# A change to a kernel

A Trainium2 kernel in raw Bass. Each change is traced through the code before it is run; then its result is given, and at the end why.

## The inputs

From the reference program:

~~~python
D_MODEL = 1024
BATCH = 1
SEQ = 128
DEPTH = 1
DEC_BATCH = 1
DEC_SEQ = 1024
PAST_LEN = 128
GRID_W = 64
D_FOURIER = 512
N_FOURIER_GROUPS = 8
FOURIER_GROUP = D_FOURIER // N_FOURIER_GROUPS
D_RWKV = D_MODEL - D_FOURIER
HEAD_SIZE = 64
N_RWKV_HEADS = D_RWKV // HEAD_SIZE
DECAY_LORA = 64
ICLR_LORA = 64
GATE_LORA = 128
D_RWKV_IN = 3 * D_RWKV + 2 * DECAY_LORA + 2 * ICLR_LORA + GATE_LORA
D_IN = D_FOURIER + D_RWKV_IN
D_FF = 2816
N_MOD = 9
RMS_EPS = 1e-6
GN_EPS = 64e-5
kernel_name = 'hybrid_fnet_rwkv7_diffusion_step'
_drawn_inputs = setup_inputs
def setup_inputs(seed: int = 0) -> dict:
    key = jax.random.key(seed)
    ks = jax.random.split(key, 32)
    f32 = jnp.float32
    def nrm(k, shape, s):
        return jax.random.normal(k, shape, f32) * s
    def unif(k, shape, lo, hi):
        return jax.random.uniform(k, shape, f32, lo, hi)
    L = DEPTH
    st_shape = (DEC_BATCH, DEPTH, N_RWKV_HEADS, HEAD_SIZE, HEAD_SIZE)
    return {
        'x_prompt': nrm(ks[0], (BATCH, SEQ, D_MODEL), 1.0),
        'x_sample': nrm(ks[1], (DEC_BATCH, DEC_SEQ, D_MODEL), 1.0),
        'state_fwd': nrm(ks[2], st_shape, 0.5),
        'state_bwd': nrm(ks[3], st_shape, 0.5),
        'c': nrm(ks[4], (DEC_BATCH, D_MODEL), 1.0),
        'c_ctx': nrm(ks[5], (D_MODEL,), 1.0),
        'w_mod': nrm(ks[6], (L, D_MODEL, N_MOD * D_MODEL), 0.5 * D_MODEL ** -0.5),
        'b_mod': nrm(ks[7], (L, N_MOD * D_MODEL), 0.02),
        'norm_g': 1.0 + nrm(ks[8], (L, 3, D_MODEL), 0.05),
        'ffn_w_gate': nrm(ks[9], (L, 2, D_MODEL, D_FF), D_MODEL ** -0.5),
        'ffn_w_up': nrm(ks[10], (L, 2, D_MODEL, D_FF), D_MODEL ** -0.5),
        'ffn_w_down': nrm(ks[11], (L, 2, D_FF, D_MODEL), D_FF ** -0.5),
        'w_in': nrm(ks[12], (L, D_MODEL, D_IN), D_MODEL ** -0.5),
        'shift_mu': unif(ks[13], (L, D_RWKV_IN), 0.2, 0.8),
        'decay_w0': unif(ks[14], (L, 2, D_RWKV), -6.0, -1.0),
        'decay_w2': nrm(ks[15], (L, 2, DECAY_LORA, D_RWKV), 0.5 * DECAY_LORA ** -0.5),
        'iclr_a0': nrm(ks[16], (L, 2, D_RWKV), 0.1),
        'iclr_a2': nrm(ks[17], (L, 2, ICLR_LORA, D_RWKV), 0.5 * ICLR_LORA ** -0.5),
        'gate_g2': nrm(ks[18], (L, GATE_LORA, D_RWKV), GATE_LORA ** -0.5),
        'k_k': 0.85 + nrm(ks[19], (L, D_RWKV), 0.05),
        'k_a': 1.0 + nrm(ks[20], (L, D_RWKV), 0.05),
        'r_k': nrm(ks[21], (L, D_RWKV), 0.1),
        'ln_x_w': 1.0 + nrm(ks[22], (L, D_RWKV), 0.05),
        'ln_x_b': nrm(ks[23], (L, D_RWKV), 0.02),
        'w_out': nrm(ks[24], (L, D_MODEL, D_MODEL), D_MODEL ** -0.5),
        'final_norm': 1.0 + nrm(ks[25], (D_MODEL,), 0.05),
    }
def setup_inputs(seed=0):
    import zlib
    import numpy as np
    out = dict(_drawn_inputs(seed))
    spreads = {}
    factors = {'state_fwd': 8.0, 'state_bwd': 8.0, 'ln_x_w': 8.0, 'ln_x_b': 34.479}
    for name, (base, spread) in spreads.items():
        noise = np.random.default_rng([zlib.crc32(name.encode()), seed]).standard_normal(out[name].shape)
        drawn = base * np.exp(spread * noise) if base else spread * noise
        out[name] = jnp.asarray(drawn.astype(out[name].dtype))
    for name, factor in factors.items():
        out[name] = (out[name] * factor).astype(out[name].dtype)
    return out
~~~

## The kernel

This version passes the check below. Parts that the changes do not touch are left out, as marked.

~~~python
from contextlib import ExitStack
from itertools import count
import numpy as np
import concourse.bass as bass
from concourse import mybir
ALU = mybir.AluOpType
ACT = mybir.ActivationFunctionType
F32 = mybir.dt.float32
F32R = mybir.dt.float32r
BF16 = mybir.dt.bfloat16
P = 128
D = 1024
# ... lines 13 to 17 left out
NC = 3
CW = T // NC
# ... lines 20 to 26 left out
HS = 64
NCH = T // HS
SCH = TS // HS
BI = 16
NZ = 15
DECAY = float(np.exp(-0.5))
RMS_EPS = 1e-6
GN_EPS = 64e-5
PRM = {}
for _name, _n in (("c", 8), ("c_ctx", 8), ("norm_g", 24), ("final_norm", 8), ("shift_mu", 15), ("w0", 8), ("a0", 8),
                  ("k_k", 4), ("k_a", 4), ("r_k", 4), ("ln_w", 4), ("ln_b", 4)):
    PRM[_name] = sum(n for _, n in PRM.values()), _n
NPRM = sum(n for _, n in PRM.values())
C_ID, C_MASK, C_ONE, C_BLK, C_CLS, C_OFF = 0, 128, 384, 512, 640, 644
# ... lines 41 to 63 left out
class Steps:
    def __init__(self, sem, names):
        self.sem, self.names, self.n = sem, list(names), 0
        self.count = {name: i + 1 for i, name in enumerate(self.names)}
        assert len(self.count) == len(self.names)
    def did(self, name, ins):
        assert self.names[self.n] == name, (self.names[self.n], name)
        self.n += 1
        ins.then_inc(self.sem, 1)
    def wait(self, eng, name):
        eng.wait_ge(self.sem, self.count[name])
# ... lines 75 to 77 left out
    def sem(self, name):
        s = self.ctx.enter_context(self.nc.semaphore(name))
        self.sems.append(s)
        return s
# ... lines 82 to 98 left out
def keep_clock(pe, sb, out, columns, n=1):
    for _ in range(n):
        pe.matmul(out[:, 0:columns], sb["cst"][:, C_ID:C_ID + P], sb["cst"][:, 0:columns], start=True, stop=True)
# ... lines 102 to 114 left out
        pe_t = Steps(pe_s, ["prm", "bias"] + [f"x{n}" for n in range(2 * NT)])
        dve_t = Steps(dve_s, ["prm", "bias"] + [f"x{n}" for n in range(0, 2 * NT, 2)])
        act_t = Steps(act_s, [f"x{n}" for n in range(1, 2 * NT, 2)])
# ... lines 118 to 163 left out
                dve_t.did("prm", dve.tensor_copy(sb["prm"][:, :], ps[:, 6, 0:NPRM]))
                pe_t.wait(dve, "bias")
                dve_t.did("bias", dve.tensor_copy(sb["bmod"][:, :], ps[:, 7, 0:NMOD * KD]))
# ... lines 167 to 179 left out
        turned, quad_copied, own, done = st.sem("turned"), st.sem("quad_copied"), st.sem("own"), st.sem("done")
# ... lines 181 to 241 left out
                steps = Steps(done, ["bias", "sc", "g", "h0", "h2"])
                steps.did("bias", dve.tensor_tensor(mod[:, :, :], mod[:, :, :],
                                                    sb["bmod"][:, :].unsqueeze(2).to_broadcast([P, NMOD * KD, 2]), ALU.add))
# ... lines 245 to 251 left out
                    last = dve.tensor_tensor(m, m, sb["prm"][:, at + i * KD:at + (i + 1) * KD].unsqueeze(2)
                                             .to_broadcast([P, KD, 2]), ALU.mult)
# ... lines 254 to 258 left out
        self.sb, self.i, self.h_hi, self.h_lo, self.inv, self.ps, self.stats, self.banks = \
            sb, i, h_hi, h_lo, inv, ps, stats, banks
        self.sq, self.nrm, self.acc = tmp
        self.final = h_lo is None
        self.pe_t = Steps(st.sem("norm_pe"), [f"{n}{c}" for c in range(NC) for n in ("sum", "wide")])
        self.act_t = Steps(st.sem("norm_act"), [
            *self.names("sq", 0, 0, KD), *self.names("sq", 1, 0, KD // 2), "sqrt0", *self.names("sq", 1, KD // 2, KD),
            *self.hi(0, 0, 3), "sqrt1", *self.hi(0, 3, KD),
            *[x for k in range(4) for x in (*self.names("sq", 2, 2 * k, 2 * k + 2), *self.hi(1, k, k + 1))],
            *self.hi(1, 4, 6), "sqrt2", *self.hi(1, 6, KD), *self.hi(2, 0, KD)])
        self.dve_t = Steps(st.sem("norm_dve"), [
            *self.names("acc", 0, 1, KD), *self.names("acc", 1, 1, KD // 2), "ms0", *self.names("acc", 1, KD // 2, KD),
            "inv0", "wide0", *self.chunk(0, 0, 2), "ms1", *self.chunk(0, 2, 4), "inv1", *self.chunk(0, 4, 5), "wide1",
            *self.chunk(0, 5, KD + 1),
            *[x for k in range(4) for x in (*self.names("acc", 2, max(1, 2 * k), 2 * k + 2), *self.chunk(1, k, k + 1))],
            *self.chunk(1, 4, 6), "ms2", *self.chunk(1, 6, 7), "inv2", *self.chunk(1, 7, 8), "wide2",
            *self.chunk(1, 8, KD + 1), *self.chunk(2, 0, KD + 1)])
    @staticmethod
    def names(name, c, first, last):
        return [f"{name}{c}_{k}" for k in range(first, last)]
# ... lines 279 to 322 left out
        inv = self.inv[:, c * NC:(c + 1) * NC]
# ... lines 324 to 354 left out
        cols = slice(c * NC, (c + 1) * NC)
# ... lines 356 to 358 left out
        inv = self.inv[:, c * NC:(c + 1) * NC]
# ... lines 360 to 365 left out
    def dve_head(self, dve):
        self.dve_sums(dve, 0, 1, KD)
        self.dve_sums(dve, 1, 1, KD // 2)
        self.dve_mean(dve, 0)
        self.dve_sums(dve, 1, KD // 2, KD)
        self.dve_inverse(dve, 0)
        self.dve_widen(dve, 0)
# ... lines 373 to 380 left out
        rstd, x = self.ps[:, self.banks[c], 0:CW], self.sb["x"]
# ... lines 382 to 410 left out
    G0, U0, G1, U1, D0, D1 = range(UNITS)
# ... lines 412 to 490 left out
                def split(g, u):
                    act.wait_ge(raw_in[u % RAW], (g * 2 + (u // RAW + 1)) * 16)
                    act.activation(w_hi[:, u, :], raw[:, u % RAW, :], ACT.Copy).then_inc(w_hi_s, 1)
# ... lines 494 to 529 left out
                def split(g, u):
                    dve.wait_ge(w_hi_s, g * UNITS + (u + 1))
                    dve.tensor_tensor(w_lo[:, u, :], raw[:, u % RAW, :], w_hi[:, u, :].bitcast(F32), ALU.subtract)\
                       .then_inc(w_lo_s, 1)
# ... lines 534 to 682 left out
                mt = Steps(mu_s, ["m0", "m1", "m2", "m3", "one", "up", "down"])
# ... lines 684 to 744 left out
        pe_t = Steps(st.sem("pe_s"), ["p0", "p1", "h"] + TOK + ["prompt", "mid"] + [f"{n}{j}" for j in range(NP) for n in "SC"])
        dve_t = Steps(st.sem("dve_s"), ["zero", "first", "e", "o"] + [n for n in TOK if n[0] == "e"] + ["mid"] +
                      [f"{n}{j}" for j in range(NP) for n in ("plus", "minus")])
        act_t = Steps(st.sem("act_s"), ["p0", "p1", "h"] + [n for n in TOK if n[0] == "o"] + ["prompt"] +
                      [f"S{j}" for j in range(NP)])
# ... lines 750 to 855 left out
        act_t = Steps(st.sem("act_s"), ["w0", "w1"] + [f"m{k}" for k in range(KD)] + [f"w{o}" for o in range(2, KD)])
        dve_t = Steps(st.sem("dve_s"), ["w0", "w1"] + [f"m{k}" for k in range(KD)] +
                      [n for o in range(KD) for n in [f"x{o}_{c}" for c in range(NC)] + [f"w{o + 2}"] * (o + 2 < KD)])
        pe_t = Steps(st.sem("pe_s"), [f"o{o}_{c}" for o in range(KD) for c in range(NC)])
# ... lines 860 to 939 left out
        self.reset = sbuf("reset", [P, T], BF16)
        self.w2, self.a2, self.g2 = sbuf("w2", [P, P]), sbuf("a2", [P, P]), sbuf("g2", [P, P])
        self.pp = sbuf("pp", [P, 10])
        self.pn = sbuf("pn", [P, 10])
        self.kk = sbuf("kk", [P, T])
        self.sq = sbuf("sq", [P, T])
        self.bonus = sbuf("bonus", [P, T])
        self.inv = sbuf("inv", [P, 2 * NT])
        self.rkv = sbuf("rkv", [P, 3, T])
        self.ar = sbuf("ar", [P, 2, 2, T])
        self.bk = sbuf("bk", [P, 2, NCH, 2, HS])
        self.gr = sbuf("gr", [P, 2, 2, NCH, 2 * HS])
        self.bt = sbuf("bt", [P, 2, NCH, P])
        self.sv = sbuf("sv", [P, 2, 2, NCH, HS])
        wt = sbuf("wt", [P, 2, 2, NCH, HS])
        self.work = sbuf("work", [P, 6144])
        self.pc = sbuf("pc", [P, 2, NCH])
        self.m = sbuf("m", [P, 2, 2, HS])
        self.mp = sbuf("mp", [P, 2, HS])
        self.m0 = sbuf("m0", [P, 2, HS])
        self.st = sbuf("st", [P, 2, HS])
# ... lines 961 to 964 left out
        self.sw, self.ai = [[w[:, n * T:(n + 1) * T] for n in (m, m + 1)] for m in (0, 2)]
        self.e1, self.e2 = [[g[:, n * T:(n + 1) * T] for n in (m, m + 1)] for m in (4, 6)]
def by_chunk(t):
    return t.rearrange("p (c n) -> p c n", c=NCH)
def reverse(t, d):
    return t[:, ::-1] if d else t
def head_sums(pe, sb, ps, x, tiles=range(NT)):
    for t in tiles:
        last = pe.matmul(ps[:, 2 * t:2 * t + 2], x[:, t * P:(t + 1) * P], sb["cst"][:, C_BLK:C_BLK + P:HS],
                         start=True, stop=True)
    return last
def spread(pe, sb, ps, wide, c):
    for t in range(NC):
        last = pe.matmul(ps[:, t * P:(t + 1) * P], wide[:, (c * NC + t) * P:(c * NC + t + 1) * P],
                         sb["cst"][:, C_ID:C_ID + P], start=True, stop=True)
    return last
# ... lines 981 to 992 stand in the diff
        self.io, self.sb, self.rw, self.zd, self.p, self.ps = io, sb, rw, zd, p, ps
# ... lines 994 to 1007 stand in the diff
        return self.rw.pn[:, PP[name]:PP[name] + 1]
    def sync(self, sp):
        rw, cols = self.rw, bass.ds(self.p * P, P)
        for n in (1, 0, 2):
            sp.dma_start(rw.rkv[:, n, :], self.zd[bass.ds(self.p + NP * n, 1), :, :].rearrange("a p t -> p (a t)"))\
              .then_inc(self.z_in[n], 16)
        for dst, name, sem in ((rw.w2, "decay_w2", self.w_in[0]), (rw.a2, "iclr_a2", self.w_in[1])):
            sp.dma_start(dst[:, :], self.io[name][0].rearrange("d i n -> (d i) n")[:, cols]).then_inc(sem, 16)
    def pe(self, pe, i):
        rw = self.rw
# ... lines 1018 to 1039 left out
    def act(self, act, i):
        rw, t = self.rw, self.act_t
        if i == 0:
            act.wait_ge(self.z_in[1], 16)
            self.dve_t.wait(act, "ka1")
            t.did("kraw", act.activation(rw.kk[:, :], rw.rkv[:, 1, :], ACT.Identity, scale=self.par("k_k")))
            t.wait(act, "kraw")
            t.did("sq", act.activation(rw.sq[:, :], rw.kk[:, :], ACT.Square))
        for name in self.act_names(i):
            if name == "sqrt":
# ... lines 1050 to 1109 stand in the diff
        lora_in, lora_s, ones = st.sem("lora_in"), st.sem("lora_s"), st.sem("ones")
        zeros, zeros_out = st.sem("zeros"), st.sem("zeros_out")
        prep = Prep(st, io, sb, rw, zd, 0, ps)
        with st.block() as block:
# ... lines 1114 to 1139 left out
            def _(dve):
                dve.memset(rw.reset[:, :], 1.0).then_inc(ones, 1)
# ... lines 1142 to 1149 stand in the diff
    inv = rw.mp[:, 0, 0:2 * NT]
    par = lambda n: rw.pp[:, PP[n]:PP[n] + 1]
    with Stage(nc) as st, nc.psum_tensor(fresh("p_ps"), [P, 8, 512], F32) as ps:
        lo, hi = ps[:, 0:3, 0:CW], ps[:, 3:6, 0:CW]
        pe_t = Steps(st.sem("pe_s"), ["mean", "gate", "var", "rstd"])
        dve_t = Steps(st.sem("dve_s"), ["y", "centre", "var", "inv", "wide", "norm", "bonus", "gate"])
        act_t = Steps(st.sem("act_s"), ["sq", "sqrt", "affine"])
# ... lines 1157 to 1200 left out
                dve_t.did("bonus", dve.tensor_tensor(y, y, rw.bonus[:, :], ALU.add))
                pe_t.wait(dve, "gate")
                dve_t.wait(dve, "bonus")
                dve_t.did("gate", dve.tensor_tensor(b3(y), hi, b3(y), ALU.mult))
# ... lines 1205 to 1208 left out
def rw_pair(nc, io, sb, rw, zd, md, nd, ud, utd, p, done, more):
    GC, NU = 3, 6
    NG, NB, LANES = NCH // GC, NCH // NU, 2 * 2 * NCH
    G1 = 2 * NG
    rows_of = [slice(HS * h, HS * h + HS) for h in range(2)]
    work, ident = rw.work, sb["cst"][:, C_ID:C_ID + P]
    rkv = rw.rkv[:, :, :].rearrange("p n t -> p (n t)")
# ... lines 1216 to 1223 left out
    at = rw.bk[:, :, :, 0, :]
    y, yb, rows = rw.y[:, :], work[:, 2 * T:3 * T], rw.kk[:, :]
    cols = lambda t, c: t[:, c * CW:(c + 1) * CW]
    norm_inv = rw.mp[:, 0, 0:2 * NT]
    par = lambda n: rw.pp[:, PP[n]:PP[n] + 1]
    order = [list(range(SCH, NCH)) + list(range(SCH)), list(range(NCH - 1, SCH - 1, -1)) + list(range(SCH - 1, -1, -1))]
    NPC = NCH - SCH
    SD = [(i, d) for i in range(NCH) for d in range(2)]
# ... lines 1232 to 1238 stand in the diff
    jobs += many("u", 0, 0, 2 * NB) + many("f", 1, 0, NB) + many("z", 1, 0, NB) + many("y", 0, 0, NB) + post("gate", NC)
    jobs += many("b", 1, 0, NG) + many("w", 1, 0, NB) + many("a", 1, 0, NB) + many("q", 1, 0, NB) + many("rkk", 0, 0, NC)
    jobs += many("x", 1, 0, NB) + many("u", 1, 0, 2 * NB) + many("y", 1, 0, NB)
    name = lambda k, d, n: f"{k}{d}_{n}"
    on_act = lambda k, d, n: k in ("n", "v", "s", "b", "a", "z", "f", "q", "y") or k == "u" and n % 2 == 0
# ... lines 1244 to 1261 stand in the diff
    act_names += act_of("u", 0) + act_of("f", 1) + act_of("z", 1) + names("affine", 0, 0, NC * done) + act_of("y", 0)
    act_names += act_of("b", 1) + act_of("a", 1) + act_of("q", 1) + act_of("u", 1) + act_of("y", 1)
    with Stage(nc) as st, nc.psum_tensor(fresh("g_ps"), [P, 8, 512], F32) as ps:
        pe_t = Steps(st.sem("pe_s"), [name(*job) for job in jobs])
        dve_t = Steps(st.sem("dve_s"), dve_names)
        act_t = Steps(st.sem("act_s"), act_names)
        pool_t = Steps(st.sem("pool_s"), ["zero", "one"])
        n_out, n_in, u_out, u_in, t_out, t_in = ([st.sem(f"{n}{d}") for d in range(2)]
# ... lines 1270 to 1280 stand in the diff
            if on_act(k, d, n):
# ... lines 1282 to 1284 left out
        with st.block() as block:
            @block.sync
            def _(sp):
# ... lines 1288 to 1318 left out
                if done:
                    pe_t.wait(sp, name("gate", 0, NC - 1))
                sp.dma_start(rw.g2[:, :], io["gate_g2"][0][:, bass.ds(p * P, P)]).then_inc(g_in, 16)
                if done:
                    dve_t.wait(sp, name("gate", 0, NC - 1))
                    sp.dma_start(md[bass.ds(p + (NP - 1), 1), :, :].rearrange("a p t -> p (a t)"), y).then_inc(y_out, 16)
                if more:
                    pe_t.wait(sp, name("x", 1, NB - 1))
                    dve_t.wait(sp, name("rkk", 0, NC - 1))
# ... lines 1328 to 1336 stand in the diff
                    sp.wait_ge(u_in[d], 16)
# ... lines 1338 to 1343 left out
            def _(pool):
                both = work[0:LANES, 2 * T + 1024:2 * T + 2048]
# ... lines 1346 to 1361 left out
            def _(pe):
# ... lines 1363 to 1368 left out
                def pair(k, d, q, count, one):
                    for j in range(count):
                        for h in range(2):
                            ins = one(ps[:, bank[k, d, 2 * q + h], :], rows_of[h], h, q * count + j, j)
                            if j == count - 1:
                                pe_t.did(name(k, d, 2 * q + h), ins)
                for n, (k, d, q) in enumerate(jobs):
# ... lines 1376 to 1437 left out
                    elif k == "y":
                        copied(pe, "x", d, q)
# ... lines 1440 to 1449 stand in the diff
                    elif k == "rstd":
                        dve_t.wait(pe, "wide")
# ... lines 1452 to 1455 left out
                for job in jobs[-8:]:
                    copied(pe, *job)
# ... lines 1458 to 1465 stand in the diff
                    spe_t.did(f"S{i}_{d}", last)
                def m_part(i, d):
# ... lines 1468 to 1500 stand in the diff
                six = out.rearrange("p (c n) -> p c n", c=NU)
                cs = slice(q * NU, (q + 1) * NU)
# ... lines 1503 to 1532 left out
            def _(dve):
                did = dve_t.did
                def ends(d):
                    act_t.wait(dve, f"P{d}")
                    did(f"pc{d}", dve.tensor_copy(rw.pc[:, d, :], rw.e1[d][:, 0 if d else HS - 1::HS]))
                def read(d):
                    start = slice(HS - 1, HS) if d else slice(0, 1)
                    here, before = (slice(0, HS - 1), slice(1, HS)) if d else (slice(1, HS), slice(0, HS - 1))
                    a, k = by_chunk(rw.ar[:, d, 0, :]), by_chunk(rw.kk[:, :])
                    did(f"first{d}", dve.tensor_copy(a[:, :, start], k[:, :, start]))
                    did(f"A{d}", dve.tensor_tensor(a[:, :, here], k[:, :, here], by_chunk(rw.e1[d])[:, :, before], ALU.mult))
                def write(d, n):
                    if n == 0:
                        act_t.wait(dve, f"iP{d}")
                    did(f"{'BK'[n]}{d}", dve.tensor_tensor(rw.bk[:, d, :, n, :], rw.bk[:, d, :, n, :], by_chunk(rw.e2[d]), ALU.mult))
                def receive(d):
                    did(f"R{d}", dve.tensor_tensor(rw.ar[:, d, 1, :], rw.rkv[:, 0, :], rw.e1[d], ALU.mult))
                def outside(d):
                    mask = sb["cst"][:, C_OFF + d * HS:C_OFF + (d + 1) * HS].unsqueeze(1).to_broadcast([P, NU, HS])
                    for q in range(NB):
                        act_t.wait(dve, name("n", d, q))
                        did(name("n", d, q), dve.tensor_tensor(
                            noff[d][:, q * NU:(q + 1) * NU, :],
                            ps[:, bank["n", d, q], 0:NU * HS].rearrange("p (c n) -> p c n", c=NU), mask, ALU.mult))
                def masked(d, q):
                    g, h = divmod(q, 2)
                    pe_t.wait(dve, name("g", d, q))
                    mask = sb["cst"][:, C_MASK + d * P:C_MASK + (d + 1) * P].unsqueeze(1).to_broadcast([P, GC, P])
                    did(name("g", d, q), dve.tensor_tensor(
                        rw.gr[:, d, h, g * GC:(g + 1) * GC, :],
                        ps[:, bank["g", d, q], 0:GC * P].rearrange("p (c n) -> p c n", c=GC), mask, ALU.mult))
                def invert(d, a, b):
                    for r in range(a, b):
# ... lines 1566 to 1573 left out
                        rows, cs = (slice(j + 1, BI), slice(0, j + 1)) if d else (slice(0, j), slice(j, BI))
# ... lines 1575 to 1583 left out
                def product(k, d):
                    for q in range(NB):
                        pe_t.wait(dve, name(k, d, q))
                        xs = x[d][:, q * NU:(q + 1) * NU, :]
                        did(name(k, d, q), dve.tensor_tensor(
                            xs, xs, ps[:, bank[k, d, q], 0:NU * HS].rearrange("p (c n) -> p c n", c=NU),
                            ALU.subtract if k == "w" else ALU.add))
# ... lines 1591 to 1617 stand in the diff
                receive(1)
                if done:
                    for c in range(NC):
                        did(name("mean", 0, c), dve.scalar_tensor_tensor(cols(y, c), out_of("mean", c), -1.0 / HS, cols(y, c),
                                                                         ALU.mult, ALU.add))
# ... lines 1623 to 1636 left out
                if done:
                    act_t.wait(dve, "sqrt")
                    did("inv", dve.reciprocal(norm_inv, norm_inv))
                    dve_t.wait(dve, "inv")
# ... lines 1641 to 1646 stand in the diff
                        act_t.wait(dve, name("affine", 0, c))
                        did(name("bonus", 0, c), dve.tensor_tensor(cols(y, c), cols(y, c), cols(rw.bonus, c), ALU.add))
                    for c in range(NC):
# ... lines 1650 to 1655 stand in the diff
                inner(1)
                if done:
                    act_t.wait(dve, name("affine", 0, NC - 1))
                did("pp", dve.tensor_copy(rw.pp[:, :], rw.pn[:, :]))
# ... lines 1660 to 1680 stand in the diff
                    for job in jobs:
                        if job[:2] == (k, d) and on_act(*job):
# ... lines 1683 to 1690 stand in the diff
                drain("s", 0)
# ... lines 1692 to 1695 left out
                if done:
                    for c in range(NC):
                        dve_t.wait(act, name("mean", 0, c))
# ... lines 1699 to 1706 left out
                if done:
                    for c in range(NC):
                        dve_t.wait(act, name("rstd", 0, c))
                        act_t.did(name("affine", 0, c), act.activation(cols(y, c), cols(y, c), ACT.Identity, bias=par("ln_b"),
                                                                       scale=par("ln_w")))
# ... lines 1712 to 1715 left out
                drain("u", 1)
# ... lines 1717 to 1736 stand in the diff
        nd, ud, utd = ([nc.dram_tensor(f"{n}_dram{d}", [P * T + HS], F32).ap() for d in range(2)] for n in ("n", "u", "ut"))
# ... lines 1738 to 1743 left out
def mixer(nc, io, sb, zd, md, xd):
    with nc.sbuf_tensor("mx_u", [P, NP, T], F32) as u:
        with nc.sbuf_tensor("h1_hi", [P, KD, T], F32R) as h_hi, nc.sbuf_tensor("h1_lo", [P, KD, T], F32R) as h_lo:
            project_stage(nc, io, sb, h_hi, h_lo, zd, u)
        fourier_stage(nc, io, sb, u, md, xd)
def out_stage(nc, io, sb, y):
    with Stage(nc) as st, nc.psum_tensor("ou_ps", [P, 8, 512], F32) as ps, nc.sbuf_tensor("ou_y", [P, 4, D], F32) as rows, \
            nc.sbuf_tensor("ou_n", [P, 3, T], F32) as tmp, nc.sbuf_tensor("ou_inv", [P, NT], F32) as inv:
# ... lines 1752 to 1795 left out
def program(nc, io, upto=99):
    with ExitStack() as ctx:
# ... lines 1798 to 1801 left out
        zd = nc.dram_tensor("z_dram", [NZ, P, T], F32).ap()
        md = nc.dram_tensor("mixed_dram", [KD, P, T], F32).ap()
        xd = nc.dram_tensor("x_dram", [KD, P, T], F32).ap()
        with nc.sbuf_tensor("x", [P, KD, T], F32) as x:
# ... lines 1806 to 1808 left out
            with nc.sbuf_tensor("h0_hi", [P, KD, T], F32R) as h_hi, nc.sbuf_tensor("h0_lo", [P, KD, T], F32R) as h_lo:
# ... lines 1810 to 1812 left out
        with nc.sbuf_tensor("x_again", [P, KD, T], F32) as x:
            sb["x"] = x
            output_stage(nc, io, sb, md, xd)
            if upto >= 3:
                with nc.sbuf_tensor("h2_hi", [P, KD, T], F32R) as h_hi, nc.sbuf_tensor("h2_lo", [P, KD, T], F32R) as h_lo:
# ... lines 1818 to 1836 left out
~~~

## The check

Each version is built for the chip and then run in the instruction-level simulator with its race detector on. The run must end, and the outputs must be finite and agree with the reference within bounds. A version can fail by a data race, a semaphore race, a deadlock, NaN or inf, wrong values, a read of memory that it has not written, or a refusal by the build. The simulator fills memory that was never written with NaN and refuses most reads of bytes that still belong to an earlier tile.

## Change 1, to the kernel above

~~~diff
--- before.py
+++ after.py
@@ -981,12 +981,14 @@
 def widen(eng, wide, inv):
     return eng.tensor_copy(wide.rearrange("p (u n) -> p u n", n=HS), inv[:, :].unsqueeze(2).to_broadcast([P, 2 * NT, HS]))
 PP = {n: i for i, n in enumerate(("w0_0", "w0_1", "a0_0", "a0_1", "k_k", "k_a", "r_k", "ln_w", "ln_b", "one_ka"))}
-PREP_PE = {1: ("ss_0", "a0_0"), 2: ("ss_1", "a0_1"), 3: ("ss_2", "a0_2"), 4: ("a1_0", ), 5: ("a1_1", ), 6: ("a1_2", ),
-           7: ("kk_0", ), 8: ("kk_1", ), 9: ("kk_2", ), 10: ("w0_0", ), 11: ("w0_1", ), 12: ("w0_2", ),
-           13: ("w1_0", ), 14: ("w1_1", ), 15: ("w1_2", )}
-PREP_ACT = {4: ("sqrt", ), 5: ("kda0", ), 7: ("kda1", )}
-PREP_DVE = {1: ("ss_0", ), 2: ("ss_1", ), 3: ("ss_2", ), 5: ("inv", "wide"), 6: ("kd0", ), 8: ("kk_0", "kd1"), 9: ("kk_1", ),
-            10: ("kk_2", ), 11: ("ak0", ), 12: ("ak1", ), 13: ("kds", ), 14: ("rkk", ), 15: ("scan0", ), 16: ("scan1", )}
+PREP_PE = {0: ("a0_0", ), 1: ("a0_1", ), 2: ("ss_0", "ss_1"), 3: ("ss_2", ), 4: ("a0_2", ), 5: ("w0_0", ), 6: ("w0_1", ),
+           7: ("kk_0", ), 8: ("kk_1", ), 9: ("kk_2", ), 10: ("w0_2", ), 11: ("a1_0", ), 12: ("a1_1", ), 13: ("a1_2", ),
+           14: ("w1_0", ), 15: ("w1_1", ), 16: ("w1_2", )}
+PREP_ACT = {2: ("kda0_0", ), 3: ("kda0_1", ), 4: ("sqrt", ), 6: ("kda0_2", ), 13: ("kda1_0", ), 14: ("kda1_1", ), 15: ("kda1_2", )}
+PREP_DVE = {3: (("ss_0", "ss_1"), ("kd0_0", )), 4: (("ss_2", ), ("kd0_1", )), 5: ((), ("inv", )), 6: (("wide", ), ()),
+            7: (("kd0_2", ), ("scan0_0", )), 8: (("kk_0", ), ("scan0_1", )), 9: (("kk_1", ), ()), 10: (("kk_2", ), ("ak0_0", )),
+            11: (("ak0_1", ), ("scan0_2", )), 12: (("ak0_2", ), ()), 13: (("ak1_0", ), ()), 14: (("kd1_0", ), ("ak1_1", )),
+            15: (("kd1_1", ), ("ak1_2", )), 16: (("kd1_2", ), ("scan1_0", )), 17: (("scan1_1", ), ("scan1_2", ))}
 class Prep:
     ITEMS = [name for i in sorted(PREP_PE) for name in PREP_PE[i]]
     def __init__(self, st, io, sb, rw, zd, p, ps):
@@ -994,14 +996,14 @@
         self.z_in, self.w_in = [st.sem(f"z_in{n}") for n in range(3)], [st.sem(f"w_in{n}") for n in range(2)]
         self.pe_t = Steps(st.sem("prep_pe"), self.ITEMS)
         self.act_t = Steps(st.sem("prep_act"), ["kraw", "sq"] + [x for i in range(NCH) for x in self.act_names(i)])
-        self.dve_t = Steps(st.sem("prep_dve"), ["pn", "ka1"] + [x for i in range(NCH) for x in self.dve_names(i)])
+        self.dve_t = Steps(st.sem("prep_dve"), ["pn", "ka1"] + [x for i in range(NCH) for slot in range(2) for x in self.dve_names(i, slot)])
     def items(self, i):
         return list(PREP_PE.get(i, ()))
     def act_names(self, i):
         out = [x for x in self.items(i) if x[0] in "wa"]
         return out + list(PREP_ACT.get(i, ()))
-    def dve_names(self, i):
-        return list(PREP_DVE.get(i, ()))
+    def dve_names(self, i, slot):
+        return list(PREP_DVE.get(i, ((), ()))[slot])
     def of(self, name):
         return (self.act_t if name[0] in "wa" else self.dve_t)
     def par(self, name):
@@ -1050,60 +1052,54 @@
                 self.dve_t.wait(act, "ss_2")
                 t.did(name, act.activation(rw.inv[:, :], rw.inv[:, :], ACT.Sqrt))
             elif name.startswith("kda"):
-                d = int(name[-1])
-                t.wait(act, f"a{d}_{NC - 1}")
-                t.did(name, act.activation(rw.bk[:, d, :, 1, :], by_chunk(rw.ai[d]), ACT.Identity, bias=self.par("one_ka"),
-                                           scale=self.par("k_a")))
+                d, c = int(name[3]), int(name[-1])
+                cs = slice(c * NCH // NC, (c + 1) * NCH // NC)
+                t.wait(act, f"a{d}_{c}")
+                t.did(name, act.activation(rw.bk[:, d, cs, 1, :], by_chunk(rw.ai[d])[:, cs], ACT.Identity,
+                                           bias=self.par("one_ka"), scale=self.par("k_a")))
             else:
                 d, c = int(name[1]), int(name[-1])
                 self.pe_t.wait(act, name)
                 dst = (rw.sw if name[0] == "w" else rw.ai)[d]
                 t.did(name, act.activation(dst[:, c * CW:(c + 1) * CW], self.ps[:, self.ITEMS.index(name) % 2, 0:CW],
                                            ACT.Sigmoid, bias=self.par(f"{name[0]}0_{d}")))
-    def dve(self, dve, i):
+    def dve_head(self, dve):
+        at, t = PRM["w0"][0], self.dve_t
+        t.did("pn", dve.tensor_copy(
+            self.rw.pn[:, 0:9].unsqueeze(2),
+            self.sb["prm"][:, at:at + 36].rearrange("p (n f) -> p n f", f=4)[:, :, bass.ds(self.p, 1)]))
+        t.wait(dve, "pn")
+        t.did("ka1", dve.tensor_scalar(self.par("one_ka"), self.par("k_a"), -1.0, 1.0, ALU.mult, ALU.add))
+    def dve(self, dve, i, slot):
         rw, t = self.rw, self.dve_t
-        if i == 0:
-            at = PRM["w0"][0]
-            t.did("pn", dve.tensor_copy(
-                rw.pn[:, 0:9].unsqueeze(2),
-                self.sb["prm"][:, at:at + 36].rearrange("p (n f) -> p n f", f=4)[:, :, bass.ds(self.p, 1)]))
-            t.wait(dve, "pn")
-            t.did("ka1", dve.tensor_scalar(self.par("one_ka"), self.par("k_a"), -1.0, 1.0, ALU.mult, ALU.add))
-        for name in self.dve_names(i):
-            d = int(name[-1]) if name[-1].isdigit() else None
-            if name.startswith("ss"):
+        for name in self.dve_names(i, slot):
+            kind, c = name.split("_") if "_" in name else (name, "0")
+            c, d = int(c), int(kind[-1]) if kind[-1].isdigit() else None
+            cols, cs = slice(c * CW, (c + 1) * CW), slice(c * NCH // NC, (c + 1) * NCH // NC)
+            if kind == "ss":
                 self.pe_t.wait(dve, name)
-                cols = slice(d * 2 * NC, (d + 1) * 2 * NC)
-                ins = dve.tensor_scalar(rw.inv[:, cols], self.ps[:, self.ITEMS.index(name) % 2, cols], 1e-24, None, ALU.max)
-            elif name == "inv":
+                six = slice(c * 2 * NC, (c + 1) * 2 * NC)
+                ins = dve.tensor_scalar(rw.inv[:, six], self.ps[:, self.ITEMS.index(name) % 2, six], 1e-24, None, ALU.max)
+            elif kind == "inv":
                 self.act_t.wait(dve, "sqrt")
                 ins = dve.reciprocal(rw.inv[:, :], rw.inv[:, :])
-            elif name == "wide":
+            elif kind == "wide":
                 t.wait(dve, "inv")
                 ins = widen(dve, rw.sq[:, :], rw.inv)
-            elif name.startswith("kk_"):
+            elif kind == "kk":
                 self.pe_t.wait(dve, name)
-                cols = slice(d * CW, (d + 1) * CW)
                 ins = dve.tensor_tensor(rw.kk[:, cols], self.ps[:, self.ITEMS.index(name) % 2, 0:CW], rw.kk[:, cols], ALU.mult)
-            elif name.startswith("kd") and d is not None:
-                self.act_t.wait(dve, f"kda{d}")
-                ins = dve.tensor_tensor(rw.bk[:, d, :, 1, :], rw.bk[:, d, :, 1, :], by_chunk(rw.rkv[:, 1, :]), ALU.mult)
-            elif name.startswith("ak"):
-                t.wait(dve, f"kk_{NC - 1}")
-                self.act_t.wait(dve, f"a{d}_{NC - 1}")
-                ins = dve.tensor_tensor(rw.bk[:, d, :, 0, :], by_chunk(rw.ai[d]), by_chunk(rw.kk[:, :]), ALU.mult)
-            elif name.startswith("scan"):
-                t.wait(dve, f"ak{d}")
-                self.act_t.wait(dve, f"w{d}_{NC - 1}")
-                ins = dve.tensor_tensor_scan(reverse(rw.ai[d], d), rw.reset[:, :], reverse(rw.sw[d], d), 0.0, ALU.mult, ALU.add)
-            elif name == "kds":
-                t.wait(dve, "kd1")
-                dve.wait_ge(self.z_in[0], 16)
-                self.pe_t.wait(dve, f"kk_{NC - 1}")
-                ins = dve.tensor_tensor(by_chunk(rw.sq[:, :]), rw.bk[:, 0, :, 1, :], rw.bk[:, 1, :, 1, :], ALU.add)
+            elif kind[:2] == "kd":
+                self.act_t.wait(dve, f"kda{d}_{c}")
+                ins = dve.tensor_tensor(rw.bk[:, d, cs, 1, :], rw.bk[:, d, cs, 1, :], by_chunk(rw.rkv[:, 1, :])[:, cs], ALU.mult)
+            elif kind[:2] == "ak":
+                t.wait(dve, f"kk_{c}")
+                self.act_t.wait(dve, f"a{d}_{c}")
+                ins = dve.tensor_tensor(rw.bk[:, d, cs, 0, :], by_chunk(rw.ai[d])[:, cs], by_chunk(rw.kk[:, :])[:, cs], ALU.mult)
             else:
-                t.wait(dve, "kds")
-                ins = dve.scalar_tensor_tensor(rw.sq[:, :], rw.sq[:, :], self.par("r_k"), rw.rkv[:, 0, :], ALU.mult, ALU.mult)
+                self.act_t.wait(dve, f"w{d}_{c}")
+                ins = dve.tensor_tensor_scan(reverse(rw.sw[d][:, cols], d), rw.reset[:, 0:CW], reverse(rw.sw[d][:, cols], d), 0.0,
+                                             ALU.mult, ALU.add)
             t.did(name, ins)
 def rw_first(nc, io, sb, rw, zd, cleared):
     with Stage(nc) as st, nc.psum_tensor(fresh("f_ps"), [P, 2, 512], F32) as ps:
@@ -1142,8 +1138,10 @@
                 dve.wait_ge(ones, 1)
                 dve.memset(rw.reset[:, ::HS], 0.0).then_inc(ones, 1)
                 dve.wait_ge(ones, 2)
+                prep.dve_head(dve)
                 for i in range(NCH):
-                    prep.dve(dve, i)
+                    for slot in range(2):
+                        prep.dve(dve, i, slot)
 def rw_last(nc, sb, rw, md, p):
     y, yb, wide, c2 = rw.y[:, :], rw.work[:, 2 * T:3 * T], rw.work[:, 0:T], rw.work[:, T:2 * T]
     b3 = lambda t: t.rearrange("p (c n) -> p c n", c=NC)
@@ -1232,7 +1230,7 @@
     old = lambda i, d: rw.m0[:, d, :] if i == NPC else rw.m[:, i % 2, d, :]
     many = lambda k, d, a, b: [(k, d, q) for q in range(a, b)]
     post = lambda k, n: many(k, 0, 0, n) if done else []
-    jobs = many("n", 0, 0, NB) + many("g", 0, 0, 8) + many("n", 1, 0, NB) + many("g", 0, 8, G1) + many("v", 0, 0, NG)
+    jobs = many("n", 0, 0, NB) + many("n", 1, 0, NB) + many("g", 0, 0, G1) + many("v", 0, 0, NG)
     jobs += [("s", 0, 0)] + many("b", 0, 0, NG) + many("a", 0, 0, NB) + many("z", 0, 0, NB) + post("mean", NC)
     jobs += many("f", 0, 0, NB) + many("g", 1, 0, 2) + many("w", 0, 0, NB) + many("g", 1, 2, 6) + many("q", 0, 0, NB)
     jobs += post("var", 1) + many("g", 1, 6, 10) + many("x", 0, 0, NB) + many("g", 1, 10, G1) + post("rstd", NC)
@@ -1244,18 +1242,18 @@
     on_dve = lambda k, d, n: k in ("n", "g", "w", "x", "mean", "var", "rstd", "gate", "rkk") or k == "u" and n % 2 == 1
     names = lambda k, d, a, b: [name(*job) for job in many(k, d, a, b)]
     inv_of = lambda d, a, b: [f"{k}{d}_{r}" for r in range(a, b) for k in ("times", "minus")]
-    share = [(BI - 1) * n // 8 for n in range(9)]
+    share = [(BI - 1) * n // 4 for n in range(5)]
     act_of = lambda k, d: [name(*job) for job in jobs if job[:2] == (k, d) and on_act(*job)]
     odd = lambda d: [name("u", d, n) for n in range(1, 2 * NB, 2)]
-    dve_names = ["y"] * done + ["pc0", "first0", "A0", "B0", "K0", "R0"] + names("n", 0, 0, NB) + ["pc1", "first1", "A1", "B1"]
-    dve_names += names("g", 0, 0, 4)
-    for n in range(8):
-        dve_names += inv_of(0, share[n], share[n + 1]) + [name("g", 0, 4 + n)]
-    dve_names += ["t0"] + names("n", 1, 0, NB) + inv_of(1, 0, BI - 1) + ["t1", "K1", "R1"]
+    dve_names = ["y"] * done + ["pc0", "first0", "A0", "B0", "pc1", "first1", "A1", "B1", "K0", "R0"]
+    dve_names += names("n", 0, 0, NB) + names("n", 1, 0, NB) + names("g", 0, 0, 8)
+    for n in range(4):
+        dve_names += inv_of(0, share[n], share[n + 1]) + [name("g", 0, 8 + n)]
+    dve_names += ["t0"] + inv_of(1, 0, BI - 1) + ["t1", "K1", "R1"]
     dve_names += names("mean", 0, 0, NC * done) + names("g", 1, 0, 2) + names("w", 0, 0, NB) + names("g", 1, 2, 6)
     dve_names += names("var", 0, 0, done) + names("g", 1, 6, 10) + names("x", 0, 0, NB) + names("g", 1, 10, G1)
-    dve_names += ["inv", "wide"] * done + names("rstd", 0, 0, NC * done) + odd(0) + names("bonus", 0, 0, NC * done)
-    dve_names += names("gate", 0, 0, NC * done) + names("w", 1, 0, NB) + names("rkk", 0, 0, NC) + names("x", 1, 0, NB) + odd(1)
+    dve_names += ["inv", "wide"] * done + names("rstd", 0, 0, NC * done) + ["rk0"] + odd(0) + names("bonus", 0, 0, NC * done)
+    dve_names += names("gate", 0, 0, NC * done) + names("w", 1, 0, NB) + ["rk1"] + names("rkk", 0, 0, NC) + names("x", 1, 0, NB) + odd(1)
     dve_names += ["pp"]
     act_names = ["P0", "iP0", "P1", "iP1"] + act_of("n", 0) + act_of("n", 1) + act_of("v", 0) + act_of("s", 0) + act_of("b", 0)
     act_names += act_of("a", 0) + act_of("z", 0) + act_of("f", 0) + names("sq", 0, 0, NC * done) + act_of("q", 0) + ["sqrt"] * done
@@ -1270,11 +1268,11 @@
                                                  for n in ("n_out", "n_in", "u_out", "u_in", "t_out", "t_in"))
         y_out, s_in, g_in, out_s = st.sem("y_out"), st.sem("s_in"), st.sem("g_in"), st.sem("out_s")
         bank = {job: n % 8 for n, job in enumerate(jobs)}
-        spe_t = Steps(st.sem("spe_s"), [x for i in range(NCH) for x in (f"S{i}_0", f"S{i}_1", f"M{i}_0", f"M{i}_1", f"Y{i}_0", f"Y{i}_1")]
-                      + ["st0", "st1"])
+        spe_t = Steps(st.sem("spe_s"), [x for i in range(NCH) for x in (f"S{i}_0", f"S{i}_1", *[f"Y{i - 1}"] * (i > 0), f"M{i}",
+                                                                  *["st"] * (i == NPC + 1))] + [f"Y{NCH - 1}"])
         sdve_t = Steps(st.sem("sdve_s"), ["zero"] + [x for i in range(NCH) for x in
                                                      [f"S{i}_0", f"S{i}_1"] + [f"M{i}_0", f"M{i}_1"]])
-        sact_t = Steps(st.sem("sact_s"), [f"Y{i}_{d}" for i, d in SD] + ["st0", "st1"])
+        sact_t = Steps(st.sem("sact_s"), [x for i in range(NCH) for x in [f"Y{i}"] + ["st"] * (i == NPC)])
         spool_t = Steps(st.sem("spool_s"), [f"mp{i}_{d}" for i, d in SD])
         prep = Prep(st, io, sb, rw, zd, p + 1, ps[:, 6:8, :]) if more else None
         def copied(eng, k, d, n):
@@ -1328,9 +1326,9 @@
                     prep.sync(sp)
                     for sem in prep.z_in + prep.w_in:
                         sp.wait_ge(sem, 16)
+                sact_t.wait(sp, "st")
                 for d, key in enumerate(("state_f", "state_b")):
-                    sact_t.wait(sp, f"st{d}")
-                    sp.dma_start(io[key][0, 0, bass.ds(p * 2, 2), :, :].rearrange("h v k -> (h v) k"), rw.mp[:, d, :])\
+                    sp.dma_start(io[key][0, 0, bass.ds(p * 2, 2), :, :].rearrange("h v k -> (h v) k"), rw.m0[:, d, :])\
                       .then_inc(out_s, 16)
                 for d in range(2):
                     sp.wait_ge(t_in[d], 16)
@@ -1440,10 +1438,10 @@
                         copied(pe, "a", d, q)
                         last = heads(out, q, lambda rows, h, c: at[rows, d, c, :], lambda rows, h, c: x[d][rows, c, :])
                     elif k in ("mean", "rkk"):
-                        if k == "mean":
-                            dve_t.wait(pe, "y")
-                        last = pe.matmul(out[:, 0:CW], sb["cst"][:, C_BLK:C_BLK + P], cols(y if k == "mean" else rw.sq, q),
-                                         start=True, stop=True)
+                        dve_t.wait(pe, "y" if k == "mean" else "rk1")
+                        for x_ in (y, ) if k == "mean" else (rw.sq, rw.kk):
+                            last = pe.matmul(out[:, 0:CW], sb["cst"][:, C_BLK:C_BLK + P], cols(x_, q),
+                                             start=x_ is not rw.kk, stop=x_ is not rw.sq)
                     elif k == "var":
                         act_t.wait(pe, name("sq", 0, NC - 1))
                         last = head_sums(pe, sb, out, rows)
@@ -1458,8 +1456,6 @@
                 def s_part(i, d):
                     c = order[d][i]
                     sdve_t.wait(pe, f"M{i - 1}_{d}" if i else "zero")
-                    if i:
-                        sact_t.wait(pe, f"Y{i - 1}_{d}")
                     for h in range(2):
                         last = pe.matmul(ps[0:HS, 2 * d + h, 0:HS], rw.ar[rows_of[h], d, 0, c * HS:(c + 1) * HS],
                                          old(i, d)[rows_of[h]], start=True, stop=True)
@@ -1468,33 +1464,45 @@
                     c = order[d][i]
                     sdve_t.wait(pe, f"S{i}_{d}")
                     for h in range(2):
-                        last = pe.matmul(ps[rows_of[h], 4 + d, 0:HS], rw.bt[:, d, c, HS * h:HS * h + HS],
+                        last = pe.matmul(ps[rows_of[h], 4, d * HS:(d + 1) * HS], rw.bt[:, d, c, HS * h:HS * h + HS],
                                          rw.sv[:, d, h, c, :], start=True, stop=True)
-                    spe_t.did(f"M{i}_{d}", last)
-                def y_part(i, d):
-                    c = order[d][i]
-                    for h in range(2):
-                        pe.matmul(ps[rows_of[h], 2 * d + h, HS:2 * HS], rw.sv[:, d, h, c, :], rw.gr[:, d, h, c, HS:2 * HS],
-                                  start=True, stop=False)
-                    for h in range(2):
-                        last = pe.matmul(ps[rows_of[h], 2 * d + h, HS:2 * HS], old(i, d)[rows_of[h]],
-                                         rw.ar[rows_of[h], d, 1, c * HS:(c + 1) * HS], start=False, stop=True)
-                    spe_t.did(f"Y{i}_{d}", last)
+                    if d:
+                        spe_t.did(f"M{i}", last)
+                def y_part(i):
+                    if i:
+                        sact_t.wait(pe, "st" if i == NPC + 1 else f"Y{i - 1}")
+                    out = lambda d, h: ps[rows_of[h], 5, d * HS:(d + 1) * HS]
+                    for d in range(2):
+                        c = order[d][i]
+                        for h in range(2):
+                            pe.matmul(out(d, h), old(i, d)[rows_of[h]], rw.ar[rows_of[h], d, 1, c * HS:(c + 1) * HS],
+                                      start=d == 0, stop=False)
+                    for d in range(2):
+                        c = order[d][i]
+                        for h in range(2):
+                            last = pe.matmul(out(d, h), rw.sv[:, d, h, c, :], rw.gr[:, d, h, c, HS:2 * HS], start=False, stop=d == 1)
+                    spe_t.did(f"Y{i}", last)
                 for i in range(NCH):
                     for d in range(2):
                         s_part(i, d)
-                    keep_clock(pe, sb, ps[:, 4, P:3 * P], 2 * P, 2 if i < 4 else 1)
-                    for part in (m_part, y_part):
-                        for d in range(2):
-                            part(i, d)
-                    if more:
+                    if i:
+                        y_part(i - 1)
+                    else:
+                        keep_clock(pe, sb, ps[:, 4, P:3 * P], 2 * P, 2)
+                    for d in range(2):
+                        m_part(i, d)
+                    if i == NPC + 1:
+                        sact_t.wait(pe, f"Y{NPC}")
+                        for h in range(2):
+                            for d in range(2):
+                                last = pe.matmul(ps[rows_of[h], 5, 2 * P + d * HS:2 * P + (d + 1) * HS], rw.st[rows_of[h], d, :],
+                                                 ident[rows_of[h], rows_of[h]], start=True, stop=True)
+                        spe_t.did("st", last)
+                    if more and prep.items(i):
                         prep.pe(pe, i)
-                for d in range(2):
-                    sact_t.wait(pe, f"Y{NCH - 1}_{d}")
-                    for h in range(2):
-                        last = pe.matmul(ps[rows_of[h], 2 * d + h, HS:2 * HS], rw.st[rows_of[h], d, :],
-                                         ident[rows_of[h], rows_of[h]], start=True, stop=True)
-                    spe_t.did(f"st{d}", last)
+                    else:
+                        keep_clock(pe, sb, ps[:, 0, P:3 * P], 2 * P)
+                y_part(NCH - 1)
             def finish(eng, tr, k, d, q, copy, neg):
                 pe_t.wait(eng, name(k, d, q))
                 out = ps[:, bank[k, d, q], 0:GC * P]
@@ -1591,27 +1599,32 @@
                 def out_of(k, c):
                     pe_t.wait(dve, name(k, 0, c))
                     return ps[:, bank[k, 0, c], 0:CW]
+                def both(d):
+                    if d == 1 and done:
+                        pe_t.wait(dve, name("rstd", 0, NC - 1))
+                    dve_t.wait(dve, f"R{d}")
+                    did(f"rk{d}", dve.scalar_tensor_tensor(by_chunk((rw.sq, rw.kk)[d][:, :]), by_chunk(rw.ar[:, d, 1, :]),
+                                                           rw.pn[:, PP["r_k"]:PP["r_k"] + 1], rw.bk[:, d, :, 1, :],
+                                                           ALU.mult, ALU.mult))
                 def inner(d):
                     for q in range(1, 2 * NB, 2):
                         finish(dve, dve_t, "u", d, q, dve.tensor_copy, lambda o, i: dve.tensor_scalar(o, i, -1.0, None, ALU.mult))
                 if done:
                     did("y", dve.tensor_tensor(y, y, yb, ALU.add))
-                ends(0)
-                read(0)
-                write(0, 0)
+                for d in range(2):
+                    ends(d)
+                    read(d)
+                    write(d, 0)
                 write(0, 1)
                 receive(0)
-                outside(0)
-                ends(1)
-                read(1)
-                write(1, 0)
+                for d in range(2):
+                    outside(d)
+                for n in range(8):
+                    masked(0, n)
                 for n in range(4):
-                    masked(0, n)
-                for n in range(8):
                     invert(0, share[n], share[n + 1])
-                    masked(0, 4 + n)
+                    masked(0, 8 + n)
                 turn(0)
-                outside(1)
                 invert(1, 0, BI - 1)
                 turn(1)
                 write(1, 1)
@@ -1641,6 +1654,7 @@
                     did("wide", widen(dve, rows, norm_inv))
                     for c in range(NC):
                         did(name("rstd", 0, c), dve.tensor_tensor(cols(y, c), out_of("rstd", c), cols(y, c), ALU.mult))
+                both(0)
                 inner(0)
                 if done:
                     for c in range(NC):
@@ -1650,6 +1664,7 @@
                         dve_t.wait(dve, name("bonus", 0, c))
                         did(name("gate", 0, c), dve.tensor_tensor(cols(y, c), out_of("gate", c), cols(y, c), ALU.mult))
                 product("w", 1)
+                both(1)
                 for c in range(NC):
                     did(name("rkk", 0, c), dve.tensor_tensor(cols(rw.bonus, c), out_of("rkk", c), cols(rw.rkv[:, 2, :], c), ALU.mult))
                 product("x", 1)
@@ -1660,21 +1675,24 @@
                 sdve_t.did("zero", dve.memset(rw.m[:, 0, :, :], 0.0))
                 if more:
                     dve_t.wait(dve, "pp")
+                    prep.dve_head(dve)
                 for i in range(NCH):
                     for d in range(2):
                         c = order[d][i]
                         spe_t.wait(dve, f"S{i}_{d}")
                         sdve_t.did(f"S{i}_{d}", dve.tensor_tensor(rw.sv[0:HS, d, :, c, :], ps[0:HS, 2 * d:2 * d + 2, 0:HS],
                                                                   rw.gr[0:HS, d, :, c, 0:HS], ALU.add))
+                    if more:
+                        prep.dve(dve, i, 0)
                     for d in range(2):
                         c = order[d][i]
                         new = rw.st[:, d, :] if i == NPC - 1 else rw.m[:, (i + 1) % 2, d, :]
-                        spe_t.wait(dve, f"M{i}_{d}")
+                        spe_t.wait(dve, f"M{i}")
                         spool_t.wait(dve, f"mp{i}_{d}")
-                        sdve_t.did(f"M{i}_{d}", dve.scalar_tensor_tensor(new, ps[:, 4 + d, 0:HS], rw.pc[:, d, c:c + 1],
+                        sdve_t.did(f"M{i}_{d}", dve.scalar_tensor_tensor(new, ps[:, 4, d * HS:(d + 1) * HS], rw.pc[:, d, c:c + 1],
                                                                         rw.mp[:, d, :], ALU.mult, ALU.add))
                     if more:
-                        prep.dve(dve, i)
+                        prep.dve(dve, i, 1)
             @block.scalar
             def _(act):
                 def drain(k, d):
@@ -1683,8 +1701,8 @@
                             finish(act, act_t, *job, lambda o, i: act.activation(o, i, ACT.Copy),
                                    lambda o, i: act.activation(o, i, ACT.Copy, scale=-1.0))
                 for d in range(2):
-                    act_t.did(f"P{d}", act.activation(rw.e1[d], rw.ai[d], ACT.Exp, scale=-DECAY))
-                    act_t.did(f"iP{d}", act.activation(rw.e2[d], rw.ai[d], ACT.Exp, scale=DECAY))
+                    act_t.did(f"P{d}", act.activation(rw.e1[d], rw.sw[d], ACT.Exp, scale=-DECAY))
+                    act_t.did(f"iP{d}", act.activation(rw.e2[d], rw.sw[d], ACT.Exp, scale=DECAY))
                 drain("n", 0)
                 drain("n", 1)
                 drain("v", 0)
@@ -1717,20 +1735,21 @@
                 drain("y", 1)
                 if done:
                     act.wait_ge(y_out, 16)
-                for i, d in SD:
-                    c = order[d][i]
-                    spe_t.wait(act, f"Y{i}_{d}")
-                    for h in range(2):
-                        last = act.activation((y, yb)[d][rows_of[h], c * HS:(c + 1) * HS], ps[rows_of[h], 2 * d + h, HS:2 * HS], ACT.Copy)
-                    sact_t.did(f"Y{i}_{d}", last)
-                    if more and d:
-                        prep.act(act, i)
-                for d in range(2):
-                    spe_t.wait(act, f"st{d}")
-                    sdve_t.wait(act, f"M{NCH - 1}_{d}")
-                    for h in range(2):
-                        last = act.activation(rw.mp[rows_of[h], d, :], ps[rows_of[h], 2 * d + h, HS:2 * HS], ACT.Copy)
-                    sact_t.did(f"st{d}", last)
+                if more:
+                    prep.act(act, 0)
+                for i in range(NCH):
+                    spe_t.wait(act, f"Y{i}")
+                    for d in range(2):
+                        c = order[d][i]
+                        last = act.activation((y, yb)[d][:, c * HS:(c + 1) * HS], ps[:, 5, d * HS:(d + 1) * HS], ACT.Copy)
+                    sact_t.did(f"Y{i}", last)
+                    if i == NPC:
+                        spe_t.wait(act, "st")
+                        for d in range(2):
+                            last = act.activation(rw.m0[:, d, :], ps[:, 5, 2 * P + d * HS:2 * P + (d + 1) * HS], ACT.Copy)
+                        sact_t.did("st", last)
+                    if more and i + 1 < NCH:
+                        prep.act(act, i + 1)
 def rwkv(nc, io, sb, zd, md):
     with ExitStack() as ctx:
         rw = Rwkv(nc, ctx)
~~~

### Trace

1. The hunks in order.
   - `PREP_PE/ACT/DVE`: new order. The `kda`, `kd`, `ak` and `scan` work is cut into three column chunks, and DVE gets two slots per trip.
   - `Prep`: `dve_head` is split out. The scan now runs in place in `rw.sw` with `rw.reset[:, 0:CW]`. `kds` and `rkk` are gone.
   - `rw_first`: calls the head and both slots.
   - `jobs`, `dve_names`: `n1` comes before `g0`; `rk0` and `rk1` are added.
   - `spe_t`, `sact_t`: new names. Y moves to bank 5, M to bank 4, and the state output to `rw.m0`.
   - `rkk`: two accumulating matmuls over `rw.sq` and `rw.kk`.
   - PE, DVE and ACT loops: `y_part` runs one trip late, and ACT reads `rw.sw` for the exponentials.

2. Sizes. T = 1152, NCH = 18, CW = 384, NPC = 18 - 16 = 2. A chunk `cs` is 6 time chunks, which is 384 columns. `rw.reset[:, 0:CW]` has zeros at 0, 64, ..., 320, so each scan chunk resets on the same boundaries. Reversing a 384-column slice keeps them, since 384 is a multiple of 64. The scan's output equals its second input exactly, so no element is overwritten before it is read. It has two SBUF tensor inputs, so the two-port split does not arise.

3. Does anyone still need the old contents? `ai` formerly became the scan result; now `P{d}` and `iP{d}` read `rw.sw[d]`, which holds it. The definition of the buffer behind `sw` is left out, so could pair scratch overwrite it before the exponentials? DVE's `outside` waits for ACT's `n`, which in `act_names` follows all four exponentials. Earlier printed DVE work writes `pc`, `ar` and `bk` (and `y`). Nothing printed hits `sw` first.

4. Prep items. ITEMS is a0_0, a0_1, ss_0, ss_1, ss_2, a0_2, w0_0, w0_1, kk_0, kk_1, kk_2, w0_2, a1_0..2, w1_0..2, alternating between two banks. The body of `prep.pe` is left out. A bank reuse needs the item two earlier to be evacuated:
   - ss_1 (trip 2) needs a0_1, in `prep.act(1)` after Y0.
   - ss_2 (trip 3) needs ss_0, in DVE trip 3 slot 0.
   - a0_2 needs ss_1, in that same slot.
   - w0_2 (trip 10) needs kk_1, in DVE trip 9.
   - a1_0 (trip 11) needs kk_2, in DVE trip 10 slot 0.

   Every source comes earlier or needs nothing later from PE.

5. Can a DVE wait close a cycle? `inv` (5, slot 1) needs `sqrt` in act(4), after a0_2 at the end of PE trip 4. `kd0_2` (7, slot 0) needs kda0_2 in act(6). `kd1_0` (14, slot 0) needs kda1_0 in act(13), which follows a1_2 at the end of PE trip 13. `scan1_2` (17) needs w1_2 in act(16), after PE trip 16. ACT enters act(i) after Y{i-1}, which PE issues in trip i before its prep item. No cycle.

6. Step lists. Each PE trip issues S_0, S_1, Y{i-1}, M{i}, then `st` at i = 3, and finally Y17; the `spe_t` list says the same. ACT does Y0, Y1, Y2, st, Y3..., as `sact_t` has it. `rk0` sits between `rstd` and `odd(0)`, `rk1` between `w1` and `rkk`; the calls `both(0)` and `both(1)` stand there.

7. First trips. Trip 0: S into banks 0-3, `keep_clock` on bank 4, M into bank 4, then a0_0 or `keep_clock` on bank 0. Is DVE still reading bank 0 then? `m_part` waited on `S0_0` and `S0_1`, so both reads are finished. DVE reads bank 4 only after `M{i}`, both directions; the next `m_part` waits for `S{i+1}_d`, later on the in-order `sdve_t` than `M{i}_1`. No collision.

8. The removed `sact_t.wait(pe, f"Y{i - 1}_{d}")` guarded banks 0-3, which Y shared. Y is now in bank 5, and DVE's read of S is covered by `M{i - 1}_{d}`. The replacement guard is in `y_part`: `"st" if i == NPC + 1 else f"Y{i - 1}"`, so PE never writes bank 5 while ACT reads it.

9. Late Y reads old state: does M overwrite it? In trip i, except trip 1 (`rw.st`), M writes `m[:, (i+1)%2]`, the buffer of `old(i-1)` unless that is `rw.m0`. DVE waits for `M{i}`, which PE issues after `y_part(i-1)`, and the Trainium skill on TensorE states that matmuls finish in program order. Trip 2 writes m[1], last read by Y1: ordered. Trip 17 writes m[0], read by Y16: ordered.

10. Accumulation in bank 5. d=0, h=0 has `start=True` and clears the bank's bits on quadrants 0-1; h=1 clears quadrants 2-3. The d=1 matmuls have `start=False` into other columns with clear bits, so they overwrite. The four `sv` matmuls then add. The Trainium skill's PSUM page names exactly this form: `first_mm` only on the first matmul in a bank × quadrant, with disjoint columns. The missing stop on d=0 has no hardware effect by the same page. Row tile 0 writes only partitions 0-63 and row tile 64 only 64-127, so different row tiles stay in different quadrants.

11. State output. At trip 3 PE waits `Y2`, then transposes `rw.st` into bank 5 columns 256-383. Its start flags clear bits, but Y2 is complete and read. `rw.st` was written by M1, and S3 waited on M2. ACT writes `rw.m0` after `st`; Y2's and S2's reads of m0 precede it on PE. DVE's `M2_d` waits `mp2_d`, and PE waited on M2, so Pool's use is also past. Sync waits `st` before its DMA.

12. `both`. `ar[:, d, 1]` is r·e1 and `bk[:, d, :, 1]` is k·e2 after `K{d}`, and e1·e2 = 1. The sum over d is therefore the old r·r_k·(kd0 + kd1). The exponent is at most 64 · 0.607 ≈ 39, finite in fp32. `K{d}` precedes `R{d}`, which is awaited. `pn` still holds pair p, since `prep.dve_head` runs after the `pp` wait. `rk1` overwrites `rw.kk`, the `rows` alias that PE's `rstd` reads; `pe_t.wait(dve, name("rstd", 0, NC - 1))` covers that.

13. `rkk`: for `rw.sq` start is true and stop false; for `rw.kk` the reverse; for `y` both are true. PE waits `rk1`, which DVE reaches after `w1`, issued earlier by PE. `prep.act(0)` rewrites kk and sq only after `z_in[1]`, which sync starts after DVE's `rkk`; that in turn waited for the matmuls.

14. `n1` before `g0`: DVE does pc1, A1, B1 and K0, R0 before any `n`, and ACT's order is unchanged. PE job 14 (`g0_8`) reuses the bank of `g0_0`, masked before the first `invert`. No cycle. Where `noff[1]` lies is left out, so its overlap with inversion scratch cannot be tested.

15. Removed `z_in[0]` wait: `rkv[:, 0]` is next read by `receive` in a later stage. In the pair stage sync waits for every `z_in`; the matching lines of `rw_first` are left out.

16. No fault appears in the printed lines. The riskiest access is M{i} writing the state that delayed Y{i-1} reads; `spe_t.wait(dve, f"M{i}")` with PE's in-order completion closes it. The residual risk is in left-out code (`prep.pe`, the aliases). The forecast is a pass.

Verdict before the run: it passes the check (chance of passing: 75 in 100).

### Result

The version passed the check. It also gave the right result on a Trainium2 chip.

## Why change 1 passed

A near version failed with a data race:

~~~text
PsumBankConflict: PSUM bank conflict (core 0): PE WRITE(g_ps1) and the earlier Activation READ(g_ps1) both use PSUM bank 7, partitions 0-31, and nothing orders them: the earlier instruction is Activation instruction #590 and engine PE is only synchronized with Activation instructions through #589.
Prior Instruction I-6802 : ACT Activation wait:S[prep_pe]>=18 out=[dt.float32@rw_wt_set+1920:[[4608, 128], [1, 384]]] in=[dt.float32@g_ps1_set+3584:[[4096, 128], [1, 384]], dt.float32@rw_pn_set+1:[[10, 128], [1, 1]], 1, 0] func=ActivationFunctionType.Sigmoid  update:S[prep_act]++1
[cut]
~~~

From that version to this one:

~~~diff
--- before.py
+++ after.py
@@ -1502,5 +1502,5 @@
                         prep.pe(pe, i)
                     else:
-                        keep_clock(pe, sb, ps[:, 6 + i % 2, :], 2 * P)
+                        keep_clock(pe, sb, ps[:, 0, P:3 * P], 2 * P)
                 y_part(NCH - 1)
             def finish(eng, tr, k, d, q, copy, neg):
~~~

The riskiest place is the filler matmul that runs when `if more and prep.items(i):` is false. With `more` true that is only trip 17, because `PREP_PE` has keys 0 to 16.

In the near version this filler wrote bank 6 + 17 % 2 = 7. `prep` is given `ps[:, 6:8, :]`, and `w1_2` has index 17 among the 18 entries of `ITEMS`, counted from 0, so it uses bank 7. The message shows its Sigmoid, which waits for `prep_pe` 18, reading bank 7 with nothing that orders PE's write after that read. Before the filler, PE has waited for ACT only through `Y15`, in `y_part(16)`. ACT runs `prep.act(act, i + 1)` with `w1_2` straight after `Y15`. That fits "only synchronized with Activation instructions through #589", though #589 being `Y15` is likely, not printed. The columns overlap too: 0 to 255 written, 0 to 383 read.

The passing line `keep_clock(pe, sb, ps[:, 0, P:3 * P], 2 * P)` writes bank 0, which in this loop only DVE reads, as the S result. `m_part` has just executed `sdve_t.wait(pe, f"S{i}_{d}")`, so that read is over in every trip. The next S matmul is on PE itself.

The rule comes from the message and from the Trainium skill's PSUM page: two engines' accesses to one bank and quadrant need an order. The chip run also gave the right result.

The trace in hindsight. The forecast was right. Step 7 decided it: "`m_part` waited on `S0_0` and `S0_1`, so both reads are finished". It worked this out for trip 0, and the same wait covers trip 17, where the near version failed.

One statement is false, in step 10: "Row tile 0 writes only partitions 0-63 and row tile 64 only 64-127". That holds for the `old(i, d)[rows_of[h]]` matmuls; the `rw.sv[:, d, h, c, :]` ones contract over all 128 partitions.

Steps 3, 4, 14 and 15 lean on left-out lines. The message's `rw_wt_set+1920` fits `sw[1]` chunk 2 (1152 + 768), which places `sw` in `wt`. The pass found no fault from the unseen `noff` placement or the `rw_first` waits.

To carry over. When filler matmuls run in trips that have no prefetch work, take each such trip and check which engine still reads the bank they write; choose a bank whose reader the same queue has already waited for by then.
